# A change to a kernel

A Trainium2 kernel in raw Bass. Each change is traced through the code before it is run; then its result is given, and at the end why.

## The inputs

From the reference program:

~~~python
D_MODEL = 2048
BATCH = 1
SEQ = 256
DEPTH = 2
N_MIXERS = 2
N_RET_LAYERS = (DEPTH + 1) // 2
N_MLA_LAYERS = DEPTH // 2
EPS = 1e-6
ROPE_BASE = 10000.0
BLOCK = 128
RET_HEADS = 8
RET_DK = D_MODEL // RET_HEADS
RET_DV = 2 * RET_DK
RET_WIDTH = RET_HEADS * RET_DV
RET_QK = RET_HEADS * RET_DK
RET_IN = 2 * RET_QK + 2 * RET_WIDTH
MLA_HEADS = 16
MLA_NOPE = 128
MLA_ROPE = 64
MLA_V = 128
MLA_Q_RANK = 512
MLA_KV_RANK = 512
MLA_WIDTH = MLA_HEADS * MLA_V
MLA_IN = MLA_Q_RANK + MLA_KV_RANK + MLA_ROPE + MLA_WIDTH
DEPTH_2 = 1
HEAD_DIM = 64
N_FOX_HEADS = 16
N_DIL_HEADS = 16
FOX_WIDTH = N_FOX_HEADS * HEAD_DIM
DIL_WIDTH = N_DIL_HEADS * HEAD_DIM
MIX_WIDTH = FOX_WIDTH + DIL_WIDTH
ROPE_THETA = 500000.0
ROPE_DIM = HEAD_DIM // 4
DILATED_PAIRS = ((128, 1), (512, 4), (2048, 16))
Q_BLOCK = 128
PEER_HEADS = 8
PEER_N_KEYS = 128
PEER_N_EXPERTS = PEER_N_KEYS * PEER_N_KEYS
PEER_KEY_DIM = 256
PEER_HALF = PEER_KEY_DIM // 2
PEER_TOPK = 16
PEER_TOKEN_BLOCK = 128
def setup_inputs(seed=0):
    out = dict(first_inputs(seed))
    for name, value in second_inputs(seed + 1).items():
        if name != "x":
            out[name + "_2"] = value
    return out
def setup_inputs(seed=0):
    import zlib
    import numpy as np
    out = dict(_drawn_inputs(seed))
    spreads = {}
    factors = {'ada_b': 3.973,
     'ret_gn_g': 4.089,
     'mla_q_norm_g': 8.0,
     'mla_kv_norm_g': 7.938,
     'fox_out_gain_2': 19.013,
     'dil_out_gain_2': 18.431,
     'ffn_norm_gain_2': 34.31,
     'final_norm_gain_2': 7.443}
    for name, (base, spread) in spreads.items():
        noise = np.random.default_rng([zlib.crc32(name.encode()), seed]).standard_normal(out[name].shape)
        drawn = base * np.exp(spread * noise) if base else spread * noise
        out[name] = jnp.asarray(drawn.astype(out[name].dtype))
    for name, factor in factors.items():
        out[name] = (out[name] * factor).astype(out[name].dtype)
    return out
~~~

## The kernel

This version passes the check below. Parts that the changes do not touch are left out, as marked.

~~~python
from contextlib import ExitStack
import numpy as np
import concourse.bass as bass
from concourse import mybir
from concourse.alu_op_type import AluOpType as ALU
F = mybir.dt.float32
FR = mybir.dt.float32r
I32 = mybir.dt.int32
U32 = mybir.dt.uint32
ACT = mybir.ActivationFunctionType
AX = mybir.AxisListType
D = 2048
# ... lines 13 to 25 left out
K_ID, K_ONE, K_PM, K_PD, K_TRI = 0, 128, 256, 384, 512
# ... lines 27 to 79 left out
    def at(self, key):
        return self.sem, self.step * self.place[key]
    def to(self, key):
        self.made += 1
        assert self.place[key] == self.made, (key, self.made)
        return self.sem, self.step
# ... lines 86 to 88 left out
    def to(self):
        self.n += 1
        return self.sem, 1
    def at(self):
        return self.sem, self.n
def flat(x):
    return x.rearrange("p a b -> p (a b)")
def build(nc, A, out):
    ctx = ExitStack()
    with ctx:
        def sem(name):
            return ctx.enter_context(nc.semaphore(name))
        def sig(name, keys, step=1):
            return Sig(sem(name), keys, step)
# ... lines 103 to 112 left out
        ps = ctx.enter_context(nc.psum_tensor("ps", [128, 8, 512], F))
        bank = [ps[:, i, :] for i in range(8)]
        def at(off, *shape, of=arena):
            n = int(np.prod(shape))
            (lo_, _), seg = next((k, v) for k, v in of.items() if k[0] <= off and off + n <= k[1])
            a = seg[:, off - lo_:off - lo_ + n]
            if len(shape) == 2:
                a = a.rearrange("p (a b) -> p a b", a=shape[0])
            if len(shape) == 3:
                a = a.rearrange("p (a b c) -> p a b c", a=shape[0], b=shape[1])
            return a
        KB = 256
        X = at(0, 2, D)
        HT = (at(16 * KB, 16, 256, of=arena_r), at(32 * KB, 16, 256, of=arena_r))
        RAWS = 48 * KB
        HLS = 80 * KB
        YG = 112 * KB
        GBA = at(144 * KB, D)
        GBB = at(152 * KB, D)
        W = 160 * KB
        small = [192 * KB]
# ... lines 134 to 138 left out
        IDN = cst[:, K_ID:K_ID + 128]
        ONES = cst[:, K_ONE:K_ONE + 128]
# ... lines 141 to 170 left out
        YS = (at(16 * KB, 32, 256, of=arena_r), at(W, 32, 256, of=arena_r))
# ... lines 172 to 187 left out
        RAW = at(144 * KB, 512)
        RT = [at(144 * KB + 512 + 512 * i, 512) for i in range(2)]
        OS = (at(16 * KB, 16, 256, of=arena_r), at(32 * KB, 16, 256, of=arena_r))
# ... lines 191 to 194 left out
        RAW2 = [at(152 * KB, 512), at(144 * KB + 1408, 512)]
        RT2 = [at(152 * KB + 512 + 512 * i, 512) for i in range(2)]
        LF, LA, LM = (at(YG + 6144 + 256 * i, 256) for i in range(3))
        LT = at(152 * KB + 1536, 2, 128)
        NOT16 = st[:, 14:15]
        CN, CONE = at(144 * KB + 896, 256), at(144 * KB + 1152, 256)
# ... lines 201 to 205 left out
        XNT, HNG = at(144 * KB, 8, 256), at(144 * KB + 1792, 2, G1C)
# ... lines 207 to 213 left out
        scratch, kept, kept2 = column(W), column(192 * KB + K_DM), column(192 * KB + K_PM)
        CA, EQ = scratch(4, 256)[0], scratch(64, 16)[0]
        VAL, IDX, IDF = scratch(16, 16)[0], scratch(16, 16)[0], scratch(16, 16)[0]
        TV, TC = scratch(8, 16)[0], scratch(128)[0]
        WK = scratch(256)[0]
        II = [scratch(128)[0] for _ in range(2)]
        IF, scratch_end = zip(*[scratch(128) for _ in range(2)])
# ... lines 221 to 227 stand in the diff
        STEPN = kept(130)[0]
        STEP, NEG, POS = STEPN[:, 0:128], STEPN[:, 128:129], STEPN[:, 129:130]
        LESS = kept(128, of=arena_r)[0]
        IDR, kept_end = kept(128, of=arena_r)
# ... lines 232 to 234 left out
        ubuf = [at(W + G2C * i, G2C) for i in range(4)] + [HNG[:, i, 0:G2C] for i in range(2)] + [at(144 * KB, G2C)]
        sbuf = [[at(W + 8192 - n * (i + 1), n) for i in range(NS)] for n in (D1, D2)]
        big = nc.alloc_sbuf_tensor_at("big", [128, 32768], F, offset=base + 16 * 1024)[:, 0:32768]
        DH = big.rearrange("p (i t) -> p i t", t=256)
        I1_ORDER = [*range(64), *range(96, 128), *range(64, 96)]
        PH = [at(144 * KB + 512 * i, 4, 128) for i in range(2)]
# ... lines 241 to 246 stand in the diff
        def row_slot(n):
            r = max(i for i, (first, _) in enumerate(RINGS) if n >= first)
            return r, (n - RINGS[r][0]) % RINGS[r][1]
        def row_buf(n):
# ... lines 251 to 264 left out
        def addw(fns, n=1024):
            for fn in fns:
                plan.append(("w", n, fn, None))
                if ticks and sum(p[0] == "w" for p in plan) % 9 in (1, 3, 5, 7, 8):
# ... lines 269 to 370 left out
        before = {}
# ... lines 372 to 462 left out
        gate_in, gate_exp, gate_made = sig("gate_in", range(2)), sig("gate_exp", range(2)), sig("gate_made", range(2))
        rows_used = sig("rows_used", range(512))
        pairs64 = range(64)
# ... lines 466 to 479 stand in the diff
        built, stored = sig("built", fours), sig("stored", fours)
        block_used = sig("block_used", range(255))
        dense_made = sig("dense_made", range(4))
        gain_made = sig("gain_made", [0])
# ... lines 484 to 490 stand in the diff
            return bank[BANK_OF[x, p]]
        def raw_of(w):
            i = entry_of[w]
# ... lines 494 to 498 left out
        def bc2(a):
            return a.unsqueeze(1).broadcast_to([128, 2, 256])
        halves2 = ((0, 128), (128, 384))
        def mla_units(i):
            each = (0,) * 12 + (3, 3, 3, 3, 2, 2)
            return range(sum(each[:i]), sum(each[:i + 1]))
        def fox_units(i):
            each = (0,) * 9 + (1, 2, 1, 2, 1, 2, 1, 2, 1, 1, 1, 1)
# ... lines 507 to 513 stand in the diff
            def small_tensors():
                sp.dma_start(cst[:, K_ONE:K_DM], A["table"][:, K_ONE:K_DM]).then_inc(*d_cst.to("all"))
                r0 = 16
                for x, (name, n) in enumerate((("norm_g", 32), ("attn_norm_gain_2", 16), ("ffn_norm_gain_2", 16),
# ... lines 518 to 538 left out
            for b in range(256):
# ... lines 540 to 547 left out
                if b == 130:
                    sp.wait_ge(*picked.at((1, 31)))
# ... lines 550 to 559 left out
        def gpsimd(g):
# ... lines 561 to 564 left out
            g.dma_start(flat(DTAB), A["decay"]).then_inc(*d_dec.to("all"))
# ... lines 566 to 587 left out
        def scalar(s):
            steps = Chain(sem("act_steps"))
            def cast(w):
# ... lines 591 to 595 left out
                s.copy(hi_of(w), raw_of(w)).then_inc(*hi_made.to(w))
            def turn(x, p, scale, bias, dst):
                T = TC_[p % 2] if x == "C" else flat(XNT[:, 2 * p:2 * p + 2, :]) if x == "E" and p < 4 else TT[p % 2]
                if p % 2:
# ... lines 600 to 602 left out
                    for j in range(2):
                        k = 2 * p + j
                        o, i_, sc = T[:, j * 256:(j + 1) * 256], bank_of_pair(x, p)[:, j * 256:(j + 1) * 256], scale[:, k:k + 1]
                        if bias is None:
                            r = s.activation(o, i_, ACT.Copy, scale=sc)
                        else:
                            r = s.activation(o, i_, ACT.Identity, scale=sc, bias=bias[:, k:k + 1])
# ... lines 610 to 613 left out
                s.copy(flat(dst[0][:, 2 * p:2 * p + 2, :]), T).then_inc(*turn_hi.to((x, p)))
            def norm(x, col):
                s.activation(st[:, col:col + 2], st[:, col:col + 2], ACT.Sqrt, bias=epsc).then_inc(*root.to(x))
# ... lines 617 to 636 left out
            def gate_copy(y, g):
                s.wait_ge(*gate_sum.at((y, g)))
                s.copy((GBA, GBB)[y][:, g * 512:(g + 1) * 512], bank[7]).then_inc(*gate_row.to((y, g)))
# ... lines 640 to 645 left out
            def flip_copy(x, i):
# ... lines 647 to 649 left out
                s.copy(PTB[i % 2], bank[6][:, 0:384]).then_inc(*flip_copied.to((x, i)))
# ... lines 651 to 669 left out
            def v_copy(h):
# ... lines 671 to 673 left out
                for t in range(2):
                    s.wait_ge(*(used_up if t else first_bank).at(w))
                    s.copy(VV[:, t, :], bank[2 + t]).then_inc(*v_copied.to((h, t)))
            def g_act(h):
# ... lines 678 to 680 left out
                for p in range(2):
                    s.wait_ge(*(used_up if p else first_bank).at(w))
                    s.activation(flat(SG[:, 2 * p:2 * p + 2, :]), bank[4 + p], ACT.Silu).then_inc(*g_silu.to((h, p)))
            def ret_roots(h):
                for t in range(2):
                    s.wait_ge(*ret_var.at((h, t)))
                    s.activation(st[:, 8 + t:9 + t], mv[:, t, 1:2], ACT.Sqrt, bias=epsc).then_inc(*ret_root.to((h, t)))
# ... lines 688 to 705 left out
            def ret_slab(i):
# ... lines 707 to 709 left out
                s.copy(flat(YS[0])[:, sl], flat(YT)[:, sl]).then_inc(*slab_hi.to(("Y", i)))
# ... lines 711 to 727 left out
            for part in range(2):
# ... lines 729 to 733 left out
                for t in range(2):
# ... lines 735 to 739 left out
                    s.activation(st[:, c:c + 1], st[:, c:c + 1], ACT.Sqrt, bias=epsc).then_inc(*lat_root.to((part, t)))
# ... lines 741 to 756 left out
            s.copy(RAW[:, 0:256], bank[2][:, 0:256]).then_inc(*rot_copied.to("KR"))
            for g in range(1, 4):
                silu_gate(g)
            def lat_group(g):
# ... lines 761 to 763 left out
                for p in range(2):
                    s.wait_ge(*(used_up if p else first_bank).at(w0 + 1))
                    s.copy(flat(QN[a][:, 2 * p:2 * p + 2, :]), bank[p]).then_inc(*qn_copied.to((g, p)))
# ... lines 767 to 771 left out
                s.copy(RAW, bank[2]).then_inc(*rot_copied.to(("M", g)))
# ... lines 773 to 778 left out
                for t in range(2):
                    s.wait_ge(*(used_up if t else first_bank).at(w0 + 7))
                    s.copy(VM[a][:, t, :], bank[2 + t]).then_inc(*vm_copied.to((g, t)))
# ... lines 782 to 784 left out
            def slab(i):
                s.wait_ge(*att_out.at(("M", 4 * i + 3)))
                sl = slice(1024 * i, 1024 * i + 1024)
                s.copy(flat(OS[0])[:, sl], flat(SGM)[:, sl]).then_inc(*slab_hi.to(("S", i)))
# ... lines 789 to 814 left out
            for g in range(6):
# ... lines 816 to 828 left out
                if g == 1:
# ... lines 830 to 832 left out
                    s.activation(LA[0:16, :], LA[0:16, :], ACT.Ln, bias=1.0).then_inc(*forget_a.to("ln"))
            def dil_groups():
                k = 0
                for j, g in enumerate(DIL_ORDER):
# ... lines 837 to 842 left out
                    for p in range(2):
                        s.wait_ge(*(used_up if p else first_bank).at(w0 + 7))
                        if g < 4:
                            if k >= 2:
                                s.wait_ge(*rotated.at(("D", k - 2)))
                            s.copy(RAW2[k % 2], bank[b0 + p]).then_inc(*rot_copied.to(("D", k)))
                            k += 1
                        else:
                            s.copy(DV[:, p, (g - 4) * 512:(g - 3) * 512], bank[b0 + p]).then_inc(*dv_copied.to((g - 4, p)))
                    yield
            def mix_part(part):
                for t in range(2):
# ... lines 855 to 859 left out
                    s.activation(st[:, c:c + 1], st[:, c:c + 1], ACT.Sqrt, bias=epsc).then_inc(*mix_root.to((t, part)))
# ... lines 861 to 903 left out
            def sel_copy(t, g):
                s.wait_ge(*sel_scored.at((t, g)))
                s.wait_ge(*hn_made.at(1))
                s.copy(SC[t][:, g * 512:(g + 1) * 512], bank[4 + g]).then_inc(*sel_copied.to((t, g)))
            s.wait_ge(*turn_lo.at(("E", 7)))
            for g in range(4):
# ... lines 910 to 914 left out
                for p in range(2):
                    s.wait_ge(*(used_up if p else first_bank).at(PQW + 8 * g + 7))
                    c = 4 * g + 2 * p
                    s.copy(flat(QT[:, c:c + 2, :]), bank[2 * (g % 2) + p]).then_inc(*query_copied.to((g, p)))
# ... lines 919 to 924 left out
            s.copy(IDR, IDN).then_inc(*rounded.to(0))
            def picks(t):
                s.wait_ge(*gate_in.at(t))
                s.activation(GT[t], GT[t], ACT.Exp).then_inc(*gate_exp.to(t))
                s.copy(flat(EFR[t]), flat(EF[t])).then_inc(*picks_rounded.to(t))
                s.wait_ge(*picks_turned.at(t))
                s.mul(SECOND[t], bank[t][:, 0:128], -1.0).then_inc(*turned_read.to(t))
            for q in pairs64:
# ... lines 933 to 940 left out
                s.copy(flat(DH[:, i1:i1 + 2, :]), bank[4 + q % 4]).then_inc(*hid_stored.to(q))
            def pick_hot_(t, q):
                o = flat(PH[q % 2])
# ... lines 944 to 950 stand in the diff
                s.wait_ge(*rows_picked.at((t, q)))
# ... lines 952 to 960 stand in the diff
                    *stored.to((t, q)))
            def gelu(t):
                s.wait_ge(*hid_all.at(t))
                s.activation(HD[t], HD[t], ACT.Gelu_apprx_tanh).then_inc(*gelud.to(t))
            def coefficients(t):
                s.wait_ge(*coef_turned.at(t))
                s.copy(CFT[t], bank[5 * t][:, 0:128]).then_inc(*coef_copied.to(t))
            def first_tile(q):
                o2 = OH2[0]
                if q < 32:
                    if q:
                        s.wait_ge(*built.at((0, q - 1)))
                    for k in range(4):
                        c = 4 * q + k
                        r = s.activation(o2[:, k, :], STEP, ACT.Abs, bias=SECOND[0][:, c:c + 1])
                    r.then_inc(*less_read.to((0, q)))
                    s.wait_ge(*less_read.at((0, q)))
                    s.activation(flat(o2), flat(o2), ACT.Relu, scale=-1.0, bias=1.0).then_inc(*second_hot.to((0, q)))
                if q:
                    store(0, q - 1)
            def second_tile(q):
                o2 = flat(OH2[q % 2])
                if q < 32:
                    s.wait_ge(*compared.at((1, q)))
                    s.wait_ge(*built.at(fours[max(31, 30 + q)]))
                    s.activation(o2, bank[2 + q % 2], ACT.Abs).then_inc(*less_read.to((1, q)))
                    s.wait_ge(*less_read.at((1, q)))
                    s.activation(o2, o2, ACT.Relu, scale=-1.0, bias=1.0).then_inc(*second_hot.to((1, q)))
# ... lines 989 to 993 left out
                    rows_copy(0, q - 1)
            for q in range(33):
                if q < 32:
# ... lines 997 to 1014 stand in the diff
                second_tile(q)
            s.wait_ge(*dense_made.at(3))
            for t in range(2):
# ... lines 1018 to 1029 left out
            for t in range(2):
                s.wait_ge(*last_sum.at(t))
                s.activation(st[:, 30 + t:31 + t], st[:, 30 + t:31 + t], ACT.Sqrt, bias=epsc).then_inc(*last_root.to(t))
        def vector(v):
# ... lines 1034 to 1047 left out
            def first_products(i, q, k):
# ... lines 1049 to 1055 left out
                else:
                    last = max(j for j in range(k) if j not in TENSOR_K)
                    v.wait_ge(*ada_v.at(entry_of_mod[q, last]))
                    r = v.scalar_tensor_tensor(out=acc, in0=w, scalar=c, in1=acc, op0=ALU.mult, op1=ALU.add)
                r.then_inc(*ada_v.to(i))
            def first_modulation(q):
                m, c = (x[:, 0:32].rearrange("p (s n) -> p s n", s=2)[:, :, 4 * q:4 * q + 4] for x in (mod, colB))
                v.wait_ge(*summed.at(("first", q)))
                v.tensor_tensor(m, bank[6 + q % 2][:, 0:8].rearrange("p (s n) -> p s n", s=2), c,
                                ALU.add).then_inc(*modded.to(("first", q)))
            def ada(i, layer, g, u):
# ... lines 1067 to 1072 left out
                for k in (2 * u, 2 * u + 1):
# ... lines 1074 to 1076 left out
                    else:
                        r = v.scalar_tensor_tensor(out=acc[h], in0=w, scalar=cact[:, k:k + 1], in1=acc[h],
                                                   op0=ALU.mult, op1=ALU.add)
                r.then_inc(*ada_v.to(i))
            def modulation(layer, g):
                c = layer * 48 + g * 4
                v.wait_ge(*summed.at((layer, g)))
                v.tensor_tensor(mod[:, c:c + 4], bank[7][:, 0:4], colB[:, c:c + 4], ALU.add).then_inc(*modded.to((layer, g)))
# ... lines 1085 to 1089 left out
            def turn(x, p, scale, bias, dst):
                T = TC_[p % 2] if x == "C" else flat(XNT[:, 2 * p:2 * p + 2, :]) if x == "E" and p < 4 else TT[p % 2]
                if p % 2 == 0:
# ... lines 1093 to 1095 left out
                    for j in range(2):
                        k = 2 * p + j
                        o, i_, sc = T[:, j * 256:(j + 1) * 256], bank_of_pair(x, p)[:, j * 256:(j + 1) * 256], scale[:, k:k + 1]
                        if bias is None:
                            r = v.tensor_scalar(o, i_, sc, None, ALU.mult)
                        else:
                            r = v.tensor_scalar(o, i_, sc, bias[:, k:k + 1], ALU.mult, ALU.add)
                    r.then_inc(*turn_v.to((x, p)))
                v.wait_ge(*turn_hi.at((x, p)))
                h, l = (flat(d[:, 2 * p:2 * p + 2, :]) for d in dst)
# ... lines 1106 to 1113 left out
            def mean_square(x, col, last):
                v.wait_ge(*last)
                v.tensor_reduce(st[:, col:col + 2], SQ, AX.X, ALU.add).then_inc(*mean_sq.to(x))
# ... lines 1117 to 1125 left out
            def project_out(x, w0, units, gate, done=0):
                for n in range(4):
# ... lines 1128 to 1130 left out
                    for t in range(2):
# ... lines 1132 to 1141 left out
                        v.tensor_tensor(xs, o, xs, ALU.add).then_inc(*out_added.to((x, n, t)))
# ... lines 1143 to 1150 left out
            def rotate(key, b, m, dst, co, si, raw, rt, sc):
# ... lines 1152 to 1163 left out
                if sc is None:
                    v.tensor_tensor(dst, rt[0][:, 0:n], rt[1][:, 0:n], ALU.add).then_inc(*rotated.to(key))
                else:
                    v.tensor_tensor(rt[0][:, 0:n], rt[0][:, 0:n], rt[1][:, 0:n], ALU.add).then_inc(*steps.to())
# ... lines 1168 to 1184 left out
            def trig():
# ... lines 1186 to 1189 left out
                for j in range(2):
# ... lines 1191 to 1193 left out
                    for sh in (0.25, 0.0):
                        v.wait_ge(*steps.at())
                        v.tensor_scalar(KK, AN, TWO_PI_INV, sh, ALU.mult, ALU.add).then_inc(*steps.to())
                        yield
                        v.wait_ge(*steps.at())
                        v.tensor_scalar(KK, KK, MAGIC, None, ALU.add).then_inc(*steps.to())
# ... lines 1200 to 1203 left out
                        for c, other in ((C1, AN), (C2, RR), (C3, RR)):
                            v.wait_ge(*steps.at())
                            v.scalar_tensor_tensor(out=RR, in0=KK, scalar=-c, in1=other, op0=ALU.mult,
                                                   op1=ALU.add).then_inc(*steps.to())
                            yield
                        if sh:
                            v.wait_ge(*steps.at())
                            v.tensor_scalar(RR, RR, 1.5707963267948966, None, ALU.add).then_inc(*steps.to())
# ... lines 1212 to 1225 left out
            for q in range(4):
# ... lines 1227 to 1230 left out
                v.scalar_tensor_tensor(out=gs[:, c], in0=mod[:, 16 + 4 * q:20 + 4 * q], scalar=1.0,
                                       in1=colA[:, 16 + 4 * q:20 + 4 * q], op0=ALU.add, op1=ALU.mult).then_inc(*gains.to(("N0", q)))
# ... lines 1233 to 1243 left out
            def qk_rotate(h):
                w = 13 if h == 0 else 24 * h + 7
                for part in range(2):
# ... lines 1247 to 1256 left out
                    v.tensor_tensor(QK[:, 2 * part + 1, :], T1[:, 1, :], T2[:, 0, :], ALU.add).then_inc(*qk_rot.to((h, part)))
# ... lines 1258 to 1324 left out
            v.scalar_tensor_tensor(out=gs, in0=mod[:, 64:80], scalar=1.0, in1=colA[:, 32:48],
                                   op0=ALU.add, op1=ALU.mult).then_inc(*gains.to("N1"))
# ... lines 1327 to 1359 left out
            def lat_group(g):
# ... lines 1361 to 1370 left out
                for p in range(2):
                    v.wait_ge(*(used_up if p else first_bank).at(w0 + 5))
                    v.tensor_copy(flat(KN[a][:, 2 * p:2 * p + 2, :]), bank[p]).then_inc(*kn_copied.to((g, p)))
# ... lines 1374 to 1385 left out
            def mla_add(n):
                for t in range(2):
# ... lines 1388 to 1393 left out
                    v.tensor_tensor(xs, o, xs, ALU.add).then_inc(*half_added.to(("O2", n, t)))
# ... lines 1395 to 1422 left out
            v.tensor_reduce(st[:, 12:14], SQG, AX.X, ALU.add).then_inc(*steps.to())
            v.wait_ge(*steps.at())
            v.tensor_scalar(st[:, 10:12], st[:, 10:12], EPS, None, ALU.add).then_inc(*steps.to())
            v.wait_ge(*steps.at())
            v.scalar_tensor_tensor(out=st[:, 12:14], in0=st[:, 10:12], scalar=EPS, in1=st[:, 12:14], op0=ALU.mult,
                                   op1=ALU.add).then_inc(*mean_sq.to("F"))
# ... lines 1429 to 1436 left out
            for g in range(6):
# ... lines 1438 to 1444 left out
                if g == 1:
                    v.wait_ge(*used_up.at(LFW + 1))
                    v.wait_ge(*d_fb.at("all"))
                    v.tensor_scalar(LF[0:16, :], bank[7][0:16, 0:256], fb[0:16, 0:1], None, ALU.add).then_inc(*forget_v.to("read"))
# ... lines 1449 to 1456 left out
                if g == 4:
# ... lines 1458 to 1463 left out
                    v.tensor_scalar(NOT16, TRI[:, 15:16], -1.0, 1.0, ALU.mult, ALU.add).then_inc(*forget_v.to("copied"))
# ... lines 1465 to 1468 left out
            v.tensor_scalar(CONE, CN, TRI[:, 15:16], NOT16, ALU.mult, ALU.add).then_inc(*gate_sides.to("ones"))
            def gate_side(i):
                if i >= 3:
                    v.wait_ge(*scored.at(("X", i - 3)))
                v.tensor_scalar(GATE[i % 3], CN, IDN[:, 16 + i:17 + i], IDN[:, i:i + 1], ALU.mult, ALU.add).then_inc(
# ... lines 1474 to 1512 left out
            def fox_add(n):
                for t in range(2):
                    xs = X[:, t, n * 512:(n + 1) * 512]
                    v.wait_ge(*(used_up if t else first_bank).at(O3 + 4 * n + 3))
                    v.tensor_tensor(xs, bank[2 * (n % 2) + t], xs, ALU.add).then_inc(*half_added.to(("O3", n, t)))
# ... lines 1518 to 1552 left out
            for n in range(4):
                for u in range(4 - (n == 3)):
                    step(O3 + 16 + 4 * n + u)
                for t in range(2):
# ... lines 1557 to 1559 left out
                    v.tensor_tensor(xs, bank[2 * (n % 2) + t], xs, ALU.add).then_inc(*out_added.to(("O3", n, t)))
# ... lines 1561 to 1563 left out
            for p in range(8):
                turn("E", p, colA[:, 64:80], None, HT)
                if p < 4:
                    v.wait_ge(*key_turned.at(p))
                    v.tensor_copy(flat(KT[:, 4 * p:4 * p + 4, :]), bank[4 + p]).then_inc(*key_copied.to(p))
# ... lines 1569 to 1589 left out
            def select(t):
                for f in range(2):
# ... lines 1592 to 1602 left out
                    v.tensor_tensor(CA.rearrange("p h (i j) -> p h i j", i=16),
                                    V2[:, :, 0, :].unsqueeze(3).broadcast_to([128, 4, 16, 16]),
                                    V2[:, :, 1, :].unsqueeze(2).broadcast_to([128, 4, 16, 16]), ALU.add).then_inc(*steps.to())
# ... lines 1606 to 1616 left out
                    for p in range(2):
# ... lines 1618 to 1621 left out
                        v.tensor_tensor(EQ, IF[p][:, s6].unsqueeze(2).broadcast_to([128, 64, 16]),
                                        IOTA.unsqueeze(1).broadcast_to([128, 64, 16]), ALU.is_equal).then_inc(*steps.to())
                        yield
                        v.wait_ge(*steps.at())
                        v.tensor_tensor(E4, E4, I2[:, :, p, :].unsqueeze(2).broadcast_to([128, 4, 16, 16]),
# ... lines 1627 to 1629 left out
                        v.tensor_reduce(EF[t][:, p, s6], EQ, AX.X, ALU.add).then_inc(*steps.to())
                        yield
                    v.wait_ge(*steps.at())
                    v.scalar_tensor_tensor(out=EI[t][:, s6].bitcast(U32), in0=EF[t][:, 0, s6], scalar=128.0,
                                           in1=EF[t][:, 1, s6],
                                           op0=ALU.mult, op1=ALU.add).then_inc(*chosen.to((t, f)))
                    v.wait_ge(*chosen.at((t, f)))
                    yield
                v.tensor_tensor(GT[t], TV, TV[:, :, 0:1].broadcast_to([128, 8, 16]), ALU.subtract).then_inc(*gate_in.to(t))
                yield
            def gates(t):
                v.wait_ge(*gate_exp.at(t))
                v.tensor_reduce(GS, GT[t], AX.X, ALU.add).then_inc(*steps.to())
# ... lines 1643 to 1645 left out
                v.tensor_tensor(GT[t], GT[t], GS.unsqueeze(2).broadcast_to([128, 8, 16]), ALU.mult).then_inc(*gate_made.to(t))
# ... lines 1647 to 1660 left out
            while left:
                next(choice)
                left -= 1
            def pick(t, q):
# ... lines 1665 to 1677 stand in the diff
                v.wait_ge(*coef_made.at(t))
            def first_ones(t, q):
                if q == 0:
                    v.wait_ge(*coef_copied.at(t))
                j = 32 * t + q - (2 if t and q else 1)
                if j >= 0:
                    v.wait_ge(*built.at(fours[j]))
                v.wait_ge(*compared.at((t, q)))
                v.scalar_tensor_tensor(out=OH1[t * (q % 2)], in0=bank[t * (q % 2)].rearrange("p (t i) -> p t i", t=4), scalar=0.0,
                                       in1=CFT[t][:, 4 * q:4 * q + 4].unsqueeze(2).broadcast_to([128, 4, 128]),
                                       op0=ALU.is_equal, op1=ALU.mult).then_inc(*first_hot.to((t, q)))
            for n in range(256):
# ... lines 1690 to 1693 left out
                v.wait_ge(*d_row[row_slot(n)[1]].at(n))
                v.tensor_tensor_reduce(row_buf(n), row_buf(n), HNG[:, t, :], 1.0, 0.0, ALU.mult, ALU.add,
                                       HD[t][:, j:j + 1]).then_inc(*rows_used.to(n))
                if n in (64, 100):
# ... lines 1698 to 1704 stand in the diff
                for q in range(64):
                    if PICK_AT[q] == n:
                        pick(*fours[q])
            def add_row(n):
                t, j = n // 128, n % 128
                v.wait_ge(*d_row[row_slot(256 + n)[1]].at(256 + n))
                if n:
# ... lines 1712 to 1722 stand in the diff
            for n in range(3, 256):
                add_row(n)
                if n < 35:
                    first_ones(1, n - 3)
            for t in range(2):
                for b in range(2):
                    xs = X[:, t, b * H2C:(b + 1) * H2C]
                    v.wait_ge(*dense_made.at(2 * t + b))
                    v.tensor_tensor(xs, bank[2 * t + b][:, 0:H2C], xs, ALU.add).then_inc(*dense_added.to(2 * t + b))
            v.wait_ge(*gain_made.at(0))
            for t in range(2):
                v.wait_ge(*last_sq.at(t))
                v.tensor_reduce(st[:, 30 + t:31 + t], st[:, 24 + 3 * t:27 + 3 * t], AX.X, ALU.add).then_inc(*last_sum.to(t))
# ... lines 1736 to 1745 left out
        def tensor(pe):
            free = [None] * 8
            def take(b):
                if free[b]:
                    pe.wait_ge(*free[b])
            def three(o, l, r, start, stop):
                (lh, ll), (rh, rl) = l, r
                pe.matmul(o, lh, rh, start=start, stop=False, skip_group_check=True)
                pe.matmul(o, lh, rl, start=False, stop=False, skip_group_check=True)
                return pe.matmul(o, ll, rh, start=False, stop=stop, skip_group_check=True)
# ... lines 1756 to 1784 left out
            def first_direct(q, k):
# ... lines 1786 to 1789 left out
                for m in range(8):
                    r = pe.matmul(bank[6 + q % 2][:, m:m + 1], raws[i % 8][:, m * 128:(m + 1) * 128], cact[:, k:k + 1],
                                  start=k == TENSOR_K[0] and m == 0, stop=False, skip_group_check=True)
                r.then_inc(*mod_t.to(i))
            def first_sum(q):
                pe.wait_ge(*ada_v.at(entry_of_mod[q, 14]))
                for m in range(8):
                    r = pe.matmul(bank[6 + q % 2][:, m:m + 1], mod_acc[q][:, m * 128:(m + 1) * 128], ONES[:, 0:1],
                                  start=False, stop=True, skip_group_check=True)
                r.then_inc(*summed.to(("first", q)))
                free[6 + q % 2] = modded.at(("first", q))
            def ada_sum(layer, g):
# ... lines 1802 to 1804 left out
                for m in range(4):
                    ms_ = slice(m * 128, (m + 1) * 128)
                    b = bank[7][:, m:m + 1]
                    pe.matmul(b, acc[0][:, ms_], ONES[:, 0:1], start=True, stop=False)
                    r = pe.matmul(b, acc[1][:, ms_], ONES[:, 0:1], start=False, stop=True)
# ... lines 1810 to 1814 left out
            def turn(x, p, src, ready):
                b = BANK_OF[x, p]
                take(b)
                for t in range(2):
                    pe.wait_ge(*ready(t, 2 * p))
                    for j in range(2):
                        k = 2 * p + j
                        r = pe.transpose(bank[b][:, j * 256 + t * 128:j * 256 + t * 128 + 128], src[:, t, k * 128:(k + 1) * 128], IDN)
# ... lines 1823 to 1844 left out
            def gate_rows(y, g):
# ... lines 1846 to 1848 left out
                pe.matmul(bank[7], ONES, flat(DG), start=True, stop=True).then_inc(*gate_sum.to((y, g)))
                free[7] = gate_row.at((y, g))
            pe.wait_ge(*d_first.at(1))
            pe.transpose(bank[1][:, 0:16], ROWA[0:16, :], IDN[0:16, 0:16]).then_inc(*cols.to("c"))
# ... lines 1853 to 1858 left out
            pe.transpose(bank[0][:, 128:256], ROWB, IDN).then_inc(*cols.to("all"))
# ... lines 1860 to 2201 left out
            for g in range(4):
# ... lines 2203 to 2205 left out
                for j in range(4):
                    c = 4 * (g % 2) + j
                    r = pe.transpose(bank[4 + g][:, j * 128:(j + 1) * 128], wk[:, c * 128:(c + 1) * 128], IDN)
# ... lines 2209 to 2236 left out
            def turn_picks(t):
                pe.wait_ge(*chosen.at((t, 1)))
                take(t)
                pe.transpose(bank[t][:, 0:128], EF[t][:, 1, :], IDN).then_inc(*picks_turned.to(t))
                free[t] = turned_read.at(t)
            for q in pairs64:
# ... lines 2243 to 2250 left out
                        r = pe.matmul(bank[4 + q % 4][:, j * 256:(j + 1) * 256], w[:, k, :], XNT[:, k, :],
                                      start=k == 0, stop=k == D1 // 128 - 1)
                    r.then_inc(*block_used.to(b))
                free[4 + q % 4] = hid_stored.at(q)
# ... lines 2255 to 2260 stand in the diff
                                  EFR[t][:, 1, :], start=True, stop=True)
                r.then_inc(*spread.to((t, q)))
                free[2] = spread_read.at((t, q))
            def less(t, q, p, b):
                take(b)
                pe.matmul(bank[b], EFR[t][:, p, :], IDR[:, 4 * q:4 * q + 4].unsqueeze(2).broadcast_to([128, 4, 128]),
# ... lines 2267 to 2295 stand in the diff
                pe.transpose(bank[5 * t][:, 0:128], HD[t], IDN).then_inc(*coef_turned.to(t))
                free[5 * t] = coef_copied.at(t)
            def compare(t, q):
                b = t * (q % 2)
                r = less(t, q, 0, b)
                free[b] = first_hot.at((t, q))
                if t:
                    r = less(t, q, 1, 2 + b)
                    free[2 + b] = less_read.at((t, q))
                r.then_inc(*compared.to((t, q)))
            def build_(t, q):
                b = 6 + q % 2
                take(b)
                pe.wait_ge(*first_hot.at((t, q)))
                pe.wait_ge(*second_hot.at((t, q)))
                o1, o2 = (OH1[q % 2], OH2[q % 2]) if t else (OH1[0], OH2[0])
                for k in range(4):
                    r = pe.matmul(bank[b][:, k * 128:(k + 1) * 128], o1[:, k, :], o2[:, k, :], start=True, stop=True)
                r.then_inc(*built.to((t, q)))
                free[b] = stored.at((t, q))
            pe.wait_ge(*rounded.at(0))
            pe.wait_ge(*hid_stored.at(63))
# ... lines 2318 to 2325 left out
            spread_(1, 0)
            add_picked(0, 30)
            for q in range(32):
                if q < 31:
# ... lines 2330 to 2347 stand in the diff
                    compare(0, q + 1)
            turn_coef(1)
            compare(1, 0)
            for q in range(32):
                if q < 31:
                    compare(1, q + 1)
                build_(1, q)
# ... lines 2355 to 2357 left out
            for n in range(16):
                r = pe.matmul(bank[4 + n // 4][:, (n % 4) * 128:(n % 4 + 1) * 128], IDN[0:16, n:n + 1].broadcast_to([16, 128]),
# ... lines 2360 to 2405 left out
~~~

## The check

Each version is built for the chip and then run in the instruction-level simulator with its race detector on. The run must end, and the outputs must be finite and agree with the reference within bounds. A version can fail by a data race, a semaphore race, a deadlock, NaN or inf, wrong values, a read of memory that it has not written, or a refusal by the build. The simulator fills memory that was never written with NaN and refuses most reads of bytes that still belong to an earlier tile.

## Change 1, to the kernel above

~~~diff
--- before.py
+++ after.py
@@ -221,7 +221,7 @@
         assert scratch_end[1] <= W + 4352
         EI, GT, HD = ([kept2(*n)[0] for _ in range(2)] for n in ((128,), (8, 16), (128,)))
         EF = [kept(2, 128)[0] for _ in range(2)]
-        SL = CFT = [EF[0][:, t, :] for t in range(2)]
+        CFT = [EF[0][:, t, :] for t in range(2)]
         GS = kept(8)[0]
         EFR = [kept(2, 128, of=arena_r)[0] for _ in range(2)]
         SECOND = [kept(128)[0] for _ in range(2)]
@@ -241,6 +241,7 @@
         OH1, OH2 = [at(kept_end, 4, 128), PH[0]], [at(144 * KB + 1024, 4, 128), PH[1]]
         assert kept_end + 512 <= LBO + 4 * 384 + 360
         G16 = at(144 * KB + 1536, 128)
+        WINDOW = at(144 * KB + 1536, 255)
         SQE = at(16 * KB, G2C)
         PR = [at(W + 4608 + 512 * i, 512) for i in range(3)]
         CO = [DH[:, :, 128 * t:128 * (t + 1)] for t in range(2)]
@@ -466,14 +467,13 @@
         hid_stored = sig("hid_stored", pairs64)
         picks_turned, turned_read = sig("picks_turned", range(2)), sig("turned_read", range(2))
         hid_all = sig("hid_all", range(2))
-        picked_turned = sig("picked_turned", range(2))
         gelud, coef_made = sig("gelud", range(2)), sig("coef_made", range(2))
         rounded, picks_rounded = sig("rounded", [0]), sig("picks_rounded", range(2))
         coef_turned, coef_copied = sig("coef_turned", range(2)), sig("coef_copied", range(2))
         fours = [(t, q) for t in range(2) for q in range(32)]
         spread, spread_read, pick_hot = sig("spread", fours), sig("spread_read", fours), sig("pick_hot", fours)
         rows_picked = sig("rows_picked", fours)
-        rows_copied = sig("rows_copied", fours[:33] + [("sum", 0)] + fours[33:] + [("sum", 1)])
+        rows_copied = sig("rows_copied", fours)
         multiplied, picked = sig("multiplied", fours), sig("picked", fours)
         first_hot = sig("first_hot", fours)
         compared, less_read, second_hot = sig("compared", fours), sig("less_read", fours), sig("second_hot", fours)
@@ -484,7 +484,8 @@
         dense_added = sig("dense_added", range(4))
         last_sq, last_sum = sig("last_sq", range(2)), sig("last_sum", range(2))
         last_root, last_made = sig("last_root", range(2)), sig("last_made", range(2))
-        SUMS = [bank[5][:, 128 * t + 128:128 * t + 256] for t in range(2)]
+        SUMS = bank[5][:, 0:128]
+        BOTH = [ps[:, b:b + 2, :].rearrange("p b (k h i) -> p (b k) h i", k=2, h=2) for b in (1, 6)]
         BANK_OF = {(x, p): 4 + p % 2 if x == "N0" else (6, 7, 0, 1)[p] if x == "C" else p for x, p in pairs}
         GATE_BANK, FOX_BANK = (4, 6, 4, 6), (0, 2, 4, 6, 0, 2)
         def bank_of_pair(x, p):
@@ -507,7 +508,7 @@
             return range(sum(each[:i]), sum(each[:i + 1])) if 0 <= i < 21 else ()
         down_rows, up_rows, down_blocks, up_blocks = A["down_rows"], A["up_rows"], A["down_blocks"], A["up_blocks"]
         PICK_AT = [146 + 5 * q // 4 for q in range(32)] + [187 + 2 * q for q in range(32)]
-        HOT_AT = [194 + 2 * q for q in range(28)] + [251]
+        HOT_AT = [192 + 2 * q for q in range(29)] + [250, 252]
         def sync(sp):
             sp.dma_start(ROWA[0:16, :], A["c"].rearrange("a (n p) -> (a n) p", p=128)).then_inc(*d_first.to(0))
             sp.dma_start(IDN, A["table"][:, K_ID:K_ID + 128]).then_inc(*d_first.to(1))
@@ -944,7 +945,11 @@
                 s.wait_ge(*spread.at((t, q)))
                 if fours.index((t, q)) >= 2:
                     s.wait_ge(*rows_picked.at(fours[32 * t + q - 2]))
-                s.activation(o, bank[2], ACT.Abs, bias=NEG).then_inc(*spread_read.to((t, q)))
+                if t:
+                    r = s.activation(o, bank[2], ACT.Abs, bias=NEG)
+                else:
+                    r = s.activation(PH[q % 2], BOTH[q % 2][:, :, 1, :], ACT.Abs, bias=NEG)
+                r.then_inc(*spread_read.to((t, q)))
                 s.wait_ge(*spread_read.at((t, q)))
                 s.activation(o, o, ACT.Relu, scale=-1.0, bias=1.0).then_inc(*pick_hot.to((t, q)))
             def rows_copy(t, q):
@@ -952,9 +957,6 @@
                 if 32 * t + q >= 3:
                     s.wait_ge(*picked.at(fours[32 * t + q - 3]))
                 s.copy(PR[(32 * t + q) % 3], bank[3 + q % 2]).then_inc(*rows_copied.to((t, q)))
-            def sums_copy(t):
-                s.wait_ge(*picked.at((t, 31)))
-                s.copy(SL[t], SUMS[t]).then_inc(*rows_copied.to(("sum", t)))
             def store(t, q):
                 s.wait_ge(*built.at((t, q)))
                 s.copy(CO[t][:, :, 4 * q:4 * q + 4], bank[6 + q % 2].rearrange("p (t i) -> p i t", t=4)).then_inc(
@@ -997,18 +999,14 @@
                     pick_hot_(1, q)
                 rows_copy(*fours[31 + q])
                 if q == 1:
-                    sums_copy(0)
-                if q == 2:
                     gelu(0)
-                if q == 4:
+                if q == 3:
                     coefficients(0)
-                if q >= 4:
-                    first_tile(q - 4)
-            sums_copy(1)
-            first_tile(29)
+                if q >= 3:
+                    first_tile(q - 3)
             first_tile(30)
+            first_tile(31)
             gelu(1)
-            first_tile(31)
             first_tile(32)
             coefficients(1)
             for q in range(33):
@@ -1665,13 +1663,24 @@
                 if q == 0:
                     v.wait_ge(*turned_read.at(t))
                 o = PR[(32 * t + q) % 3]
+                if (t, q) == (0, 0):
+                    v.wait_ge(*hid_stored.at(63))
+                    v.memset(WINDOW, 0.0).then_inc(*steps.to())
+                    v.wait_ge(*steps.at())
+                    v.memset(WINDOW[:, 127:128], 1.0).then_inc(*steps.to())
+                    v.wait_ge(*steps.at())
                 v.wait_ge(*rows_copied.at((t, q)))
-                v.scalar_tensor_tensor(out=o, in0=bank[1 if t else q % 2], scalar=POS, in1=o, op0=ALU.is_equal,
-                                       op1=ALU.mult).then_inc(*multiplied.to((t, q)))
+                if t:
+                    r = v.scalar_tensor_tensor(out=o, in0=bank[1], scalar=POS, in1=o, op0=ALU.is_equal, op1=ALU.mult)
+                else:
+                    o4 = o.rearrange("p (k i) -> p k i", k=4)
+                    r = v.scalar_tensor_tensor(out=o4, in0=BOTH[q % 2][:, :, 0, :], scalar=POS, in1=o4, op0=ALU.is_equal,
+                                               op1=ALU.mult)
+                r.then_inc(*multiplied.to((t, q)))
             def hidden(t):
                 v.wait_ge(*rows_used.at(128 * t + 127))
-                v.wait_ge(*picked_turned.at(t))
-                v.tensor_tensor(HD[t], HD[t], bank[5 * t][:, 0:128], ALU.add).then_inc(*hid_all.to(t))
+                v.wait_ge(*picked.at((t, 31)))
+                v.tensor_tensor(HD[t], HD[t], SUMS, ALU.add).then_inc(*hid_all.to(t))
             def coefficients(t):
                 v.wait_ge(*gelud.at(t))
                 v.tensor_tensor(HD[t], HD[t], flat(GT[t]), ALU.mult).then_inc(*coef_made.to(t))
@@ -1698,7 +1707,7 @@
                     gates((64, 100).index(n))
                 if n == 188:
                     hidden(0)
-                if n == 192:
+                if n == 190:
                     coefficients(0)
                 if n in HOT_AT:
                     first_ones(0, HOT_AT.index(n))
@@ -1712,11 +1721,9 @@
                     v.wait_ge(*rows_used.at(256 + n - 1))
                 v.scalar_tensor_tensor(out=X[:, t, D2:], in0=row_buf(256 + n), scalar=HD[t][:, j:j + 1], in1=X[:, t, D2:],
                                        op0=ALU.mult, op1=ALU.add).then_inc(*rows_used.to(256 + n))
-            first_ones(0, 29)
             hidden(1)
-            first_ones(0, 30)
+            first_ones(0, 31)
             add_row(0)
-            first_ones(0, 31)
             coefficients(1)
             add_row(1)
             add_row(2)
@@ -2255,6 +2262,15 @@
             def spread_(t, q):
                 if q == 0:
                     pe.wait_ge(*picks_rounded.at(t))
+                if t == 0:
+                    b = (1, 6)[q % 2]
+                    take(b)
+                    for k in range(4):
+                        r = pe.matmul(flat(BOTH[q % 2][:, k]), IDR[:, 4 * q + k:4 * q + k + 1].broadcast_to([128, 128]),
+                                      flat(EFR[0]), start=True, stop=True)
+                    r.then_inc(*spread.to((t, q)))
+                    free[b] = multiplied.at((t, q))
+                    return
                 take(2)
                 for k in range(4):
                     r = pe.matmul(bank[2][:, k * 128:(k + 1) * 128], IDR[:, 4 * q + k:4 * q + k + 1].broadcast_to([128, 128]),
@@ -2267,29 +2283,29 @@
                           start=True, stop=False)
                 return pe.matmul(bank[b], IDR, LESS.unsqueeze(1).broadcast_to([128, 4, 128]), start=False, stop=True)
             def pick_rows(t, q):
-                b, b1 = 3 + q % 2, 1 if t else q % 2
+                b = 3 + q % 2
                 take(b)
                 pe.wait_ge(*pick_hot.at((t, q)))
                 for k in range(4):
-                    pe.matmul(bank[b][:, k * 128:(k + 1) * 128], DH[:, :, 128 * t + 4 * q + k], PH[q % 2][:, k, :],
+                    r = pe.matmul(bank[b][:, k * 128:(k + 1) * 128], DH[:, :, 128 * t + 4 * q + k], PH[q % 2][:, k, :],
                               start=True, stop=True)
-                take(b1)
-                for k in range(4):
-                    r = pe.matmul(bank[b1][:, k * 128:(k + 1) * 128], IDR[:, 4 * q + k:4 * q + k + 1].broadcast_to([128, 128]),
-                                  EFR[t][:, 0, :], start=True, stop=True)
+                if t:
+                    take(1)
+                    for k in range(4):
+                        r = pe.matmul(bank[1][:, k * 128:(k + 1) * 128], IDR[:, 4 * q + k:4 * q + k + 1].broadcast_to([128, 128]),
+                                      EFR[t][:, 0, :], start=True, stop=True)
+                    free[1] = multiplied.at((t, q))
                 r.then_inc(*rows_picked.to((t, q)))
-                free[b1], free[b] = multiplied.at((t, q)), rows_copied.at((t, q))
+                free[b] = rows_copied.at((t, q))
             def add_picked(t, q):
                 pe.wait_ge(*multiplied.at((t, q)))
                 for k in range(4):
-                    r = pe.matmul(SUMS[t][:, 4 * q + k:4 * q + k + 1], PR[(32 * t + q) % 3][:, k * 128:(k + 1) * 128],
-                                  ONES[:, 0:1], start=True, stop=True)
+                    n = 4 * q + k
+                    r = pe.matmul(SUMS, WINDOW[:, 127 - n:255 - n], PR[(32 * t + q) % 3][:, k * 128:(k + 1) * 128],
+                                  start=n == 0, stop=n == 127, skip_group_check=True)
                 r.then_inc(*picked.to((t, q)))
-            def turn_picked(t):
-                take(5 * t)
-                pe.wait_ge(*rows_copied.at(("sum", t)))
-                pe.transpose(bank[5 * t][:, 0:128], SL[t], IDN).then_inc(*picked_turned.to(t))
-                free[5 * t] = hid_all.at(t)
+                if q == 31:
+                    free[5] = hid_all.at(t)
             def turn_coef(t):
                 take(5 * t)
                 pe.wait_ge(*coef_made.at(t))
@@ -2330,18 +2346,15 @@
                     spread_(1, q + 1)
                 pick_rows(1, q)
                 if q == 1:
-                    turn_picked(0)
+                    take(5)
                 add_picked(*fours[31 + q])
-                if q == 3:
+                if q == 2:
                     turn_coef(0)
                     compare(0, 0)
-                if q >= 4:
-                    build_(0, q - 4)
-                    compare(0, q - 3)
+                if q >= 3:
+                    build_(0, q - 3)
+                    compare(0, q - 2)
             add_picked(1, 31)
-            build_(0, 28)
-            compare(0, 29)
-            turn_picked(1)
             for q in (29, 30, 31):
                 build_(0, q)
                 if q < 31:
~~~

### Trace

**Step 1. Inventory of the diff.**
- `SL` is dropped; `CFT` still aliases `EF[0]`.
- `WINDOW` is new: 255 floats at 144 KB + 1536, over `G16` and the tail of `XNT`.
- `picked_turned` and the two `("sum", t)` keys of `rows_copied` are removed.
- `SUMS` becomes one [128,128] region in bank 5. `BOTH` views banks 1–2 and 6–7 as [128, 4, 2, 128].
- `HOT_AT` becomes 192..248, then 250 and 252.
- Scalar: `pick_hot_` reads `BOTH` for t=0; `sums_copy` is gone; the first tiles move one trip earlier.
- Vector: two memsets of `WINDOW`; `pick` reads `BOTH` for t=0; `hidden` waits `picked`; `coefficients(0)` moves to n=190.
- PE: `spread_` for t=0 writes bank pairs; `pick_rows` loses its second spread for t=0; `add_picked` accumulates; `turn_picked` is gone; `take(5)` is added.

**Step 2. WINDOW bytes.** It covers 1536..1790 past 144 KB. `OH2[0]` ends at 1535 and `HNG` starts at 1792, so there is no clash with either. `XNT` row 6 covers 1536..1791 and is read by the hidden matmuls. The vector waits `hid_stored.at(63)` before the first memset, and that store follows every such matmul. The memsets are chained by `steps`. PE reads `WINDOW` only after `multiplied.at((0, 0))`, which follows both. The load of `G16` lies in left-out lines, so its order against the last `WINDOW` read cannot be judged.

**Step 3. The sum.** For column n, `WINDOW[:, 127 - n:255 - n]` puts its single 1 at index 127 in column n. The product therefore sends the column sum of `PR` to output row n. For n=0 the slice is 127..254, for n=127 it is 0..127; both are inside 255. `start=n == 0` clears bank 5's written bits once and the other 127 matmuls add. PSUM row n then holds the sums by second index, in the layout of `HD[t]` [token, pick], so no transpose is needed. For t=1, `take(5)` waits `hid_all.at(0)` before `add_picked(1, 0)`. This part is sound.

**Step 4. BOTH shape.** Each bank holds k=2 × h=2 × 128 = 512 columns. Output k is 256 columns inside one bank, matching `flat(EFR[0])`. Half 0 is the first index and half 1 the second; `pick` reads 0 and `pick_hot_` reads 1, each [128,4,128]. The shapes agree.

**Step 5. Bank pairs inside t=0.** Trip q=0 takes bank 1 and q=1 takes bank 6. Banks 6 and 7 were last used by hidden pairs 62 and 63, covered by `pe.wait_ge(*hid_stored.at(63))`. Bank 2's older reader was a query copy on the scalar queue, ahead of `hid_stored(63)`. For q=2, `take(1)` waits `multiplied(0,0)`, and that follows `rows_copied(0,0)`, hence `rows_picked(0,0)`, hence `pick_hot(0,0)`. So both readers of the pair are done. A middle trip such as q=16 waits `multiplied(0,14)` the same way. Only `free[b]` with b in (1, 6) is recorded; `free[2]` and `free[7]` are not.

**Step 6. Does the unrecorded bank 7 matter?** `build_(0, 0)` takes bank 6, which waits `multiplied(0,31)`. `build_(0, 1)` writes bank 7 later on the same queue. The readers of bank 7 for q=31 are thereby finished, so this one is covered.

**Step 7. Does the unrecorded bank 2 matter?** Trip (0,30) has q%2=0, so it uses banks 1 and 2; k=2 and k=3 lie in bank 2. Its last reader is vector `pick(0, 30)` with `in0=BOTH[q % 2][:, :, 0, :]`, signalling `multiplied(0,30)`. The next writer of bank 2 is `spread_(1, 0)`, whose `take(2)` uses `free[2]`. No t=0 spread sets it any more, so the value is older than all of t=0. The wait on `picks_rounded.at(1)` concerns `EFR[1]` only.

**Step 8. Could an earlier PE wait cover multiplied(0,30)?**
- `spread_(0, 31)` took bank 6: `multiplied(0,29)`.
- `pick_rows(0, 31)` takes bank 4, `rows_copied(0,29)`, and waits `pick_hot(0,31)`. The old code also took bank 1 there, but that was `multiplied(0,29)`, for a bank no longer involved.
- `add_picked(0, 30)`, which does wait `multiplied(0,30)`, is printed after `spread_(1, 0)`.

The head of the PE loop is left out, but rows for (0,31) must be issued before the t=1 loop, and neither spread nor rows code in its printed body waits for `multiplied(0,30)`.

**Step 9. Could the scalar chain cover it?** `pick_hot(0,31)` needs `spread(0,31)` and `rows_picked(0,29)`. It proves `spread_read(0,30)` finished, so the scalar's read of bank 2 is safe. It proves nothing of the vector's `pick(0, 30)`, which waits `rows_copied(0,30)`. The printed trip puts `pick_hot_(1,q)` before `rows_copy(*fours[31+q])`, so by that pattern `rows_copy(0,30)` comes after `pick_hot_(0,31)`. PE writes to bank 2 and the vector read of it are then unordered. The Trainium skill's page "PSUM — Partial Sum Buffer" says a TensorE write with a VectorE read in one bank and quadrant is a collision, not arbitrated. If the write lands first, (0,30) also compares against the second tile's indices.

**Step 10. Vector and PE order elsewhere.** `hidden(0)` at n=188 needs `picked(0,31)`, which PE issues in t=1 trip 0 after `pick_rows(1,0)`; nothing there needs a later vector step. `pick(1,0)` at 187 frees bank 1 for trip 1, then `take(5)` needs `hid_all(0)` from n=188. Trip 2 needs `pick(1,1)` at 189 and `turn_coef(0)` needs n=190. `first_ones(0,0)` at 192 needs `coef_copied(0)`, made in scalar trip 3 after `rows_copy(1,2)`. `HOT_AT` has 31 entries, q=0..30, and q=31 follows `hidden(1)`. No cycle appears.

**Step 11. Weighing.** The handover from t=0 to t=1 leaves bank 2 with no wait between vector `pick(0, 30)` and PE `spread_(1, 0)`. It lies on every run of the code, and a race detector should report it ahead of any value comparison. Wrong values are the second possibility. The unseen `G16` load is a lesser risk of the same kind. The forecast is a data race on PSUM bank 2.

Verdict before the run: it fails with a data race (chance of passing: 7 in 100).

### Result

The version failed with a data race.

~~~text
PsumBankConflict: PSUM bank conflict (core 0): DVE READ(ps) and the earlier PE WRITE(ps) both use PSUM bank 2, partitions 0-31, and nothing orders them: the earlier instruction is PE instruction #12147 and engine DVE is only synchronized with PE instructions through #12135.
Prior Instruction I-27429 :  PE Matmult out=[dt.float32@ps_set+1408:[[4096, 128], [1, 128]]] in=[dt.float32r@r192_61_set+1946:[[3840, 128], [1, 128]], dt.float32r@r192_61_set+2591:[[3840, 128], [0, 128]]] start_tensor_calc=True stop_tensor_calc=True tile_size=(128, 128) tile_position=(0, 0)  update:S[spread]++1
Current Instruction I-12367 : DVE TensorScalarPtr wait:S[rows_copied]>=31 out=[dt.float32@s160_58_set+4608:[[8192, 128], [1, 512]]] in=[dt.float32@ps_set+512:[[4096, 128], [256, 4], [1, 128]], dt.float32@s192_60_set+2459:[[3840, 128], [1, 1]], dt.float32@s160_58_set+4608:[[8192, 128], [1, 512]]] op0=AluOpType.is_equal reverse0=False op1=AluOpType.mult reverse1=False apply_transpose=False is_tensor_scalar_addr=False is_scalar_tensor_tensor=True is_tensor_tensor_scan=False negate_second_output=False  update:S[multiplied]++1
~~~

## Trying a fix

Steps 7 to 9 found it. I-27429, writing `ps+1408` (bank 2, column 384), is the k=3 matmul of `spread_(1, 0)`; I-12367, waiting `rows_copied>=31`, is `pick(0, 30)` reading banks 1 and 2. The repair must record `multiplied` for both banks of each pair.

~~~diff
--- before.py
+++ after.py
@@ -2270,5 +2270,5 @@
                                       flat(EFR[0]), start=True, stop=True)
                     r.then_inc(*spread.to((t, q)))
-                    free[b] = multiplied.at((t, q))
+                    free[b] = free[b + 1] = multiplied.at((t, q))
                     return
                 take(2)
~~~

`take(2)` in `spread_(1, 0)` now waits for `pick(0, 30)`, which itself follows the scalar read of the pair. Neither that pick nor what the vector issues before it waits for `spread_(1, 0)` or later PE work, so no cycle appears, and no count or space changes. Bank 7 is recorded as well, mending the same slip. What remains is what the first fault may have hidden: the load of `G16` over `WINDOW`, or another left-out user of those bytes. Chance of passing: 77 in 100.

The patched version passed the check.

The pass confirms that recording both banks orders `spread_(1, 0)` behind `pick(0, 30)`, and it cures the fault; the patched version was not run on a chip. Given up is only that spread's unsafe start before the vector read. The `free[7]` record was not tested alone, and step 6 shows that bank already covered. So the repair did not have to record both banks, as the try says: the reported pair needed only the record for bank 2. The `G16` load stays in left-out lines; the passing check reported nothing there. No other printed place needs mending.

## Why change 1 failed

The deciding rule comes from the message: two engines using one PSUM bank in the same 32 partitions need an order.

In the original kernel the t = 0 spread in bank 2 was read only by the scalar engine and freed by `spread_read`. The vector read bank 0 or 1, freed through `free[b1]`. The change makes the vector read bank 2 as well for even `q`, but records that read in `free[1]` alone, so `take(2)` does not wait for it.

On a chip, a TensorE write that overlaps a VectorE read in one bank and quadrant could end the run with an error or with wrong results (not run).

The trace in hindsight. The forecast was right, and steps 7 to 9 decided it. Steps 8 and 9 leaned on the left-out head of the PE loop and on scalar order inferred "by that pattern"; the message confirms that nothing in those lines ordered the pair. Bank 7, covered in step 6 by `build_(0, 0)`, was not blamed. The `G16` doubt of step 2 is not in the message, and the patched version passes the check with that placement unchanged. The trace named no second fault, and the runs showed none. The words "by second index" in step 3 are loose: the columns of a row of `SUMS` are the picks of one token, as the layout named in the same sentence says.

To carry over. When a PSUM tile grows from one bank to a view over two, check for each bank of the view that its next writer waits for the view's last readers, through that bank's own release record or through an earlier wait on the writer's queue. Follow the next writer of the second bank above all where the loop hands over to code that still uses the old one-bank layout.
